# A change to a kernel

A Trainium2 kernel in Tile. Each change is traced through the code before it is run; then its result is given, and at the end why.

## The inputs

From the reference program:

~~~python
D_MODEL = 1024
BATCH = 1
SEQ = 512
DEPTH = 1
GRID_W = 64
CTX_LEN = 256
N_MIXERS = 4
EPS = 1e-6
N_MOD = 6
FNET_GROUPS = 4
FNET_GROUP_DIM = D_MODEL // FNET_GROUPS
NA_HEADS = 16
NA_HEAD_DIM = D_MODEL // NA_HEADS
NA_WIN_ROWS = 8
NA_WIN_COLS = 16
SG_CHUNK = 128
SG_GROUPS = 4
SG_DIM = D_MODEL
SG_GROUP_DIM = SG_DIM // SG_GROUPS
ATT_HEADS = 16
ATT_KV_HEADS = 4
ATT_GROUP = ATT_HEADS // ATT_KV_HEADS
ATT_HEAD_DIM = D_MODEL // ATT_HEADS
ATT_Q_BLOCK = 128
ROPE_THETA = 10000.0
FFN_DIM = 2816
FFN_CONV = 3
MIX_WIDTH = D_MODEL
RWKV_WIDTH = MIX_WIDTH // 2
POOL_WIDTH = MIX_WIDTH - RWKV_WIDTH
HEAD_SIZE = 64
N_HEADS = RWKV_WIDTH // HEAD_SIZE
D_DECAY_LORA = max(32, int(round(1.8 * RWKV_WIDTH ** 0.5 / 32)) * 32)
D_AAA_LORA = max(32, int(round(1.8 * RWKV_WIDTH ** 0.5 / 32)) * 32)
D_GATE_LORA = max(32, int(round(0.6 * RWKV_WIDTH ** 0.8 / 32)) * 32)
POOL_WINDOWS = (2, 4, 8, 16)
N_POOL_GROUPS = len(POOL_WINDOWS)
RWKV_COLS = sum(SPLIT_SIZES[:6])
def setup_inputs(seed=0):
    out = dict(first_inputs(seed))
    for name, value in second_inputs(seed + 1).items():
        if name != "x":
            out[name + "_2"] = value
    return out
def setup_inputs(seed=0):
    import zlib
    import numpy as np
    out = dict(_drawn_inputs(seed))
    spreads = {}
    factors = {'b_mod': 4.217,
     'g_norm_mix': 8.0,
     'g_norm_ffn': 7.515,
     'b_ffn_conv': 38.191,
     'w_lora_up_2': 7.835,
     'a0_2': 4.908,
     'ln_b_2': 8.0,
     'k_k_2': 3.08}
    for name, (base, spread) in spreads.items():
        noise = np.random.default_rng([zlib.crc32(name.encode()), seed]).standard_normal(out[name].shape)
        drawn = base * np.exp(spread * noise) if base else spread * noise
        out[name] = jnp.asarray(drawn.astype(out[name].dtype))
    for name, factor in factors.items():
        out[name] = (out[name] * factor).astype(out[name].dtype)
    return out
~~~

## The kernel

This version passes the check below. Parts that the changes do not touch are left out, as marked.

~~~python
import math
import numpy as np
import concourse.bass as bass
import concourse.tile as tile
from concourse import mybir
F32 = mybir.dt.float32
F32R = mybir.dt.float32r
F16 = mybir.dt.float16
AF = mybir.ActivationFunctionType
ALU = mybir.AluOpType
MULT, ADD, SUB = ALU.mult, ALU.add, ALU.subtract
P = 128
S = 512
D = 1024
KD = D // P
FF = 2816
NF = FF // P
THIRDS = ((0, 8), (8, 15), (15, 22))
NPAIR = 4
NCH = S // P
C0 = math.exp(-0.5)
FSCALE = 1.0 / math.sqrt(512.0 * 256.0)
_VEC = [
# ... lines 24 to 29 left out
_OFF = {}
# ... lines 31 to 34 left out
NV = _n
def _cols(v):
    return np.ascontiguousarray(np.reshape(v, (-1, P)).T)
def _blocks(w):
    k, m = w.shape
    return np.ascontiguousarray(w.reshape(k // P, P, m // P, P).transpose(2, 1, 0, 3)).reshape(m // P, P, k)
# ... lines 41 to 68 left out
_VP = np.concatenate([np.r_[j * P + 64:j * P + P, j * P:j * P + 64] for j in range(NPAIR)])
def _layout(inp):
# ... lines 71 to 81 left out
    def glu(g, u):
        return np.ascontiguousarray(np.stack([_blocks(g), _blocks(u)], axis=1))
# ... lines 84 to 96 left out
    parts = [w[:, 1536:1600], z64, w[:, 1600:1696], z32]
# ... lines 98 to 109 left out
    def put(name, v):
        o, n = _OFF[name]
        vec[:, o:o + n] = _cols(v)
# ... lines 113 to 121 left out
    put("nm", a["mix_norm_2"][0])
    put("n2", a["ffn2_norm_2"][0])
    put("nf", a["final_norm_2"])
    mu = a["mu_shift_2"][0]
# ... lines 126 to 136 left out
    put("gneps", np.full(P, 64e-5, f))
    sg = np.ones(P, f)
    sg[0] = -1.0
    put("sgn", sg)
    out["vec"] = vec
    out["lmat"], out["c32"], out["c16"] = _consts()
    return out
def _build(nc, tc, A, outT, tap=None):
    PSUM = bass.MemoryType.PSUM
    V, SC, G, PE = nc.vector, nc.scalar, nc.gpsimd, nc.tensor
    if tap is None:
        def tap(name, ap):
            pass
    def tt(out, a, b, op, eng=V):
        eng.tensor_tensor(out=out, in0=a, in1=b, op=op)
    def stt(out, a, s, b, op0, op1, eng=V):
        eng.scalar_tensor_tensor(out=out, in0=a, scalar=s, in1=b, op0=op0, op1=op1)
    def act(out, a, func, scale=1.0, bias=0.0):
        SC.activation(out=out, in_=a, func=func, scale=scale, bias=bias)
    pp_cm = tc.tile_pool(name="pp", bufs=1)
    pp = pp_cm.__enter__()
    wp_cm = tc.tile_pool(name="wp", bufs=2)
    wp = wp0 = wp_cm.__enter__()
    vec = pp.tile([P, NV], F32, name="vec")
    nc.sync.dma_start(out=vec, in_=A["vec"])
    def vc(name, j=0, n=1):
        o, w = _OFF[name]
        return vec[:, o + j:o + j + n]
    h = [pp.tile([P, S], F32, name=f"h{k}") for k in range(KD)]
    xh = [pp.tile([P, S], F32R, name=f"xh{k}") for k in range(KD)]
    xl = [pp.tile([P, S], F32R, name=f"xl{k}") for k in range(KD)]
    ones = pp.tile([P, P], F32, name="ones")
    V.memset(ones, 1.0)
    wsel = {"q": None, "n": 0}
    def wload(ap, n):
        wsel["n"] += 1
        wp = wp0 if wsel["q"] is None or wsel["n"] % 2 else wsel["q"]
        raw = wp.tile([P, 1024], F32, tag="raw", name="raw")
        nc.sync.dma_start(out=raw[:, :n], in_=ap)
        wh = wp.tile([P, 1024], F32R, tag="wh", name="wh")
        SC.copy(wh[:, :n], raw[:, :n])
        wl = wp.tile([P, 1024], F32R, tag="wl", name="wl")
        tt(wl[:, :n], raw[:, :n], wh[:, :n].bitcast(F32), SUB)
        return wh, wl
    def gemm(ps, w, ks, rh, rl, first, last, k0=0):
        wh, wl = w
        n = len(ks)
        for i, k in enumerate(ks):
            cs = slice((k0 + i) * P, (k0 + i + 1) * P)
            f, l = first and i == 0, last and i == n - 1
            PE.matmul(ps, wh[:, cs], rh[k], start=f, stop=False)
            PE.matmul(ps, wh[:, cs], rl[k], start=False, stop=False)
            PE.matmul(ps, wl[:, cs], rh[k], start=False, stop=l)
    def split(k, src, scale):
        act(xh[k], src, AF.Copy, scale=scale)
        stt(xl[k], src, scale, xh[k].bitcast(F32), MULT, SUB)
    class Stat:
        def __init__(self, pool, name, tags=("st_acc", "st_sq"), bufs=2):
            self.pool, self.name, self.n, self.tags, self.bufs = pool, name, 0, tags, bufs
            self.acc = pool.tile([P, S], F32, tag=tags[0], name=name + "_acc", **({} if bufs is None else {"bufs": bufs}))
            self.last = None
        def add(self, src, scale=1.0):
            if self.n == 0:
                act(self.acc, src, AF.Square, scale=scale)
            else:
                sq = self.pool.tile([P, S], F32, tag=self.tags[1], name="sq", **({} if self.bufs is None else {"bufs": self.bufs}))
                act(sq, src, AF.Square, scale=scale)
                if self.n == KD - 1:
                    self.last = sq
                else:
                    tt(self.acc, self.acc, sq, ADD, eng=G)
            self.n += 1
        def sums(self, psp, tag, bufs=None):
            ps = psp.tile([P, S], F32, tag=tag, name=self.name + "_ps", **({} if bufs is None else {"bufs": bufs}))
            PE.matmul(ps, ones, self.acc, start=True, stop=False)
            PE.matmul(ps, ones, self.last, start=False, stop=True)
            return ps
    def rstd(ps, out, tmp, scale=1.0 / D):
        act(tmp, ps, AF.Sqrt, scale=scale, bias=vc("eps"))
        V.reciprocal(out=out, in_=tmp)
    mods = {}
    cact = pp.tile([P, 8], F32, name="cact")
    def mod_steps(ci, pool, psp, ptag, pbufs, rawp):
        acc = pool.tile([P, D], F32, tag="macc", name=f"macc{ci}", bufs=2 if ci < 5 else 1)
        for k in range(KD):
            raw = rawp()
            nc.sync.dma_start(out=raw, in_=A["w_mod"][ci, k])
            if k == 0:
                act(acc, raw, AF.Copy, scale=cact[:, 0:1])
            else:
                stt(acc, raw, cact[:, k:k + 1], acc, MULT, ADD)
            yield
        m = pp.tile([P, 8], F32, name=f"mod{ci}")
        for hh in range(2):
            pm = psp.tile([P, 4, P], F32, tag=ptag, name="pm", **({} if pbufs is None else {"bufs": pbufs}))
            for j in range(4):
                cs = slice((hh * 4 + j) * P, (hh * 4 + j + 1) * P)
                PE.matmul(pm[:, j, 0:96], acc[:, cs], ones[:, 0:96], start=True, stop=True)
            tt(m[:, hh * 4:hh * 4 + 4], pm[:, :, 0], vc("b_mod", ci * 8 + hh * 4, 4), ADD)
        mods[ci] = m
        yield
    with tc.tile_pool(name="wqs", bufs=2) as wq, tc.tile_pool(name="sp", bufs=1) as sp, tc.tile_pool(name="ps0", bufs=4, space=PSUM) as psp:
        wsel["q"] = wq
        xab = sp.tile([P, 4, D], F32, name="xab")
        for i in (0, 2, 1, 3):
            nc.sync.dma_start(out=xab[:, i, :], in_=A["xab"][i])
        lm = sp.tile([P, 2, 1024], F32, name="lm")
        for i in range(2):
            nc.sync.dma_start(out=lm[:, i, :], in_=A["lmat"][i])
        act(cact, vc("c", 0, 8), AF.Silu)
        def mod_in(ci):
            return mod_steps(ci, sp, psp, "aux", 2, lambda: sp.tile([P, D], F32, tag="mraw", name="mraw", bufs=3))
        ssq = sp.tile([P, 4], F32, name="ssq")
        rs = sp.tile([P, 4], F32, name="rs")
        for i in range(4):
            junk = sp.tile([P, D], F32, tag="tb", name="junk", bufs=2)
            SC.activation(out=junk, in_=xab[:, i, :], func=AF.Square, accum_out=ssq[:, i:i + 1])
        act(rs, ssq, AF.Sqrt, scale=1.0 / D, bias=vc("eps"))
        V.reciprocal(out=rs, in_=rs)
        rsg = sp.tile([P, 1], F32, name="rsg")
        tt(rsg, rs[:, 2:3], vc("sgn"), MULT)
        xe = [sp.tile([P, D], F32, name=f"xe{i}") for i in range(2)]
        xo = [sp.tile([P, D], F32, name=f"xo{i}") for i in range(2)]
        xeo = sp.tile([P, D], F32, name="xeo")
        for i in range(2):
            tb = sp.tile([P, D], F32, tag="tb", name="tb", bufs=2)
            act(tb, xab[:, 2 + i, :], AF.Copy, scale=rs[:, 2 + i:3 + i])
            stt(xe[i], xab[:, i, :], rs[:, i:i + 1], tb, MULT, ADD)
            stt(xo[i], xab[:, i, :], rs[:, i:i + 1], tb, MULT, SUB)
            if i == 0:
                tb = sp.tile([P, D], F32, tag="tb", name="tb", bufs=2)
                act(tb, xab[:, 2, :], AF.Copy, scale=rsg)
                stt(xeo, xab[:, 0, :], rs[:, 0:1], tb, MULT, ADD)
        gs1 = sp.tile([P, 8], F32, name="gs1")
        sh1 = sp.tile([P, 8], F32, name="sh1")
        def mod_half(ci, gname, gs, sh):
            yield from mod_in(ci)
            m, hf = mods[ci], ci - 3 if ci > 2 else ci
            cs = slice(4 * hf, 4 * hf + 4)
            stt(gs[:, cs], m[:, 0:4], 1.0, vc(gname, 4 * hf, 4), ADD, MULT)
            V.tensor_copy(sh[:, cs], m[:, 4:8])
        for _ in mod_half(0, "g_mix", gs1, sh1):
            pass
        for g in range(4):
# ... lines 281 to 283 left out
            Z = []
            for t in range(2):
                ct = 2 * g + t
                cs = slice(ct * P, (ct + 1) * P)
                ps = psp.tile([P, S], F32, tag="mm", name="zps", bufs=6)
# ... lines 289 to 293 left out
                z = sp.tile([P, S], F32, tag="Z", name="Z", bufs=4)
# ... lines 295 to 297 left out
            for t in range(2):
                ct = 2 * g + t
                ps = psp.tile([P, S], F32, tag="mm", name="gps", bufs=6)
# ... lines 301 to 306 left out
                gsn = sp.tile([P, 255], F32, tag="gsn", name="gsn", bufs=2)
                SC.copy(gsn, ps[:, 257:512])
                F = sp.tile([P, S], F32, tag="F", name="F", bufs=2)
# ... lines 310 to 319 left out
        gs2 = pp.tile([P, 8], F32, name="gs2")
        sh2 = pp.tile([P, 8], F32, name="sh2")
        def later():
            yield from mod_in(2)
            yield from mod_half(3, "g_ffn", gs2, sh2)
            yield from mod_half(4, "g_ffn", gs2, sh2)
        lat = later()
        for _ in range(5):
            next(lat)
        st = Stat(sp, "s1")
        for m in range(KD):
            w = wload(A["fnet"][m], 1024)
            ps = psp.tile([P, S], F32, tag="mm", name="fps", bufs=6)
            gemm(ps, w, range(KD), xh, xl, True, True)
            for _ in range(4):
                next(lat, None)
# ... lines 336 to 339 left out
        tmp = sp.tile([P, S], F32, name="r1t")
        R = sp.tile([P, S], F32, name="r1")
        rstd(st.sums(psp, "aux", 2), R, tmp)
        for k in range(KD):
            zz = sp.tile([P, S], F32, tag="F", name="zz", bufs=2)
            tt(zz, h[k], R, MULT)
            z2 = sp.tile([P, S], F32, tag="Z", name="z2", bufs=4)
            act(z2, zz, AF.Identity, scale=gs2[:, k:k + 1], bias=sh2[:, k:k + 1])
            SC.copy(xh[k], z2)
            tt(xl[k], z2, xh[k].bitcast(F32), SUB)
            tap(f"z{k}", z2)
    def ffn(psp, fp, gu, dn, hidden, down_scale, post):
        ring = {}
        def emit_up(fs):
            ws, pss = {}, {}
            for f in fs:
                for i in range(2):
                    ws[f, i] = wload(A[gu][f, i], 1024)
                    pss[f, i] = psp.tile([P, S], F32, tag="mm", name=f"up{i}")
            if len(fs) == 1:
                steps = [range(KD)]
            else:
                steps = [range(KD - 1), [KD - 1]]
            for s in steps:
                for f in fs:
                    for i in range(2):
                        gemm(pss[f, i], ws[f, i], s, xh, xl, s[0] == 0, s[-1] == KD - 1, k0=s[0])
            for f in fs:
                hm = hidden(f, pss[f, 0], pss[f, 1])
                hh = fp.tile([P, S], F32R, tag="hmh", name="hmh", bufs=11)
                SC.copy(hh, hm)
                hl = fp.tile([P, S], F32R, tag="hml", name="hml", bufs=11)
                tt(hl, hm, hh.bitcast(F32), SUB)
                ring[f] = (hh, hl)
        nxt = 0
        for ti, (a, b) in enumerate(THIRDS):
            want = list(range(nxt, min(b + 1, NF)))
            if nxt == 0:
                emit_up(want[:2])
                want = want[2:]
            for f in want:
                emit_up([f])
            nxt = min(b + 1, NF)
            lastt = ti == len(THIRDS) - 1
            rh = {f: ring[f][0] for f in range(a, b)}
            rl = {f: ring[f][1] for f in range(a, b)}
            for m in range(KD):
                w = wload(A[dn][m, :, a * P:b * P], (b - a) * P)
                ps = psp.tile([P, S], F32, tag="mm", name="dps")
                gemm(ps, w, range(a, b), rh, rl, True, True)
                stt(h[m], ps, down_scale(m), h[m], MULT, ADD)
                if lastt:
                    post(m)
    R1 = pp.tile([P, S], F32, name="R1")
    with tc.tile_pool(name="wq0", bufs=2) as wq, tc.tile_pool(name="f0", bufs=1) as fp, tc.tile_pool(name="ps1", bufs=8, space=PSUM) as psp:
        wsel["q"] = wq
        def hidden0(f, pg, pu):
            t = fp.tile([P, S], F32, tag="cv", name="cv", bufs=2)
            act(t, pg, AF.Identity, scale=vc("cw1", f), bias=vc("cb", f))
            stt(t[:, 1:S], pg[:, 0:S - 1], vc("cw0", f), t[:, 1:S], MULT, ADD)
            stt(t[:, 0:S - 1], pg[:, 1:S], vc("cw2", f), t[:, 0:S - 1], MULT, ADD)
            s = fp.tile([P, S], F32, tag="sl", name="sl", bufs=2)
            act(s, t, AF.Silu)
            hm = fp.tile([P, S], F32, tag="hm", name="hm", bufs=2)
            tt(hm, s, pu, MULT)
            for _ in range(2):
                next(mod5, None)
            return hm
        mod5 = mod_steps(5, fp, psp, "mm", None, lambda: wq.tile([P, D], F32, tag="raw", name="mraw"))
        gfn = fp.tile([P, 8], F32, name="gfn")
        tt(gfn, vc("g_final", 0, 8), vc("n1", 0, 8), MULT)
        sa, sb = Stat(fp, "s2a"), Stat(fp, "s2b")
        def post0(m):
            split(m, h[m], gfn[:, m:m + 1])
            sa.add(h[m])
            sb.add(h[m], scale=vc("g_final", m))
        ffn(psp, fp, "gu0", "dn0", hidden0, lambda m: mods[5][:, m:m + 1], post0)
        tmp = fp.tile([P, S], F32, name="r2t")
        Ra = fp.tile([P, S], F32, name="r2a")
        rstd(sa.sums(psp, "mm"), Ra, tmp)
        Ra2 = fp.tile([P, S], F32, name="r2a2")
        tt(Ra2, Ra, Ra, MULT)
        tmp2 = fp.tile([P, S], F32, name="r2t2")
        tt(tmp2, sb.sums(psp, "mm"), Ra2, MULT)
        tmp3 = fp.tile([P, S], F32, name="r2t3")
        Rb = fp.tile([P, S], F32, name="r2b")
# ... lines 426 to 430 left out
    def glu_hidden(fp, R):
        def hidden(f, pg, pu):
            t = fp.tile([P, S], F32, tag="cv", name="cv", bufs=2)
            tt(t, pg, R, MULT)
            s = fp.tile([P, S], F32, tag="sl", name="sl", bufs=2)
            act(s, t, AF.Silu)
            u = fp.tile([P, S], F32, tag="uu", name="uu", bufs=2)
            tt(u, pu, R, MULT)
            hm = fp.tile([P, S], F32, tag="hm", name="hm", bufs=2)
            tt(hm, s, u, MULT, eng=G)
            return hm
        return hidden
    R2 = pp.tile([P, S], F32, name="R2")
    with tc.tile_pool(name="wq1", bufs=2) as wq, tc.tile_pool(name="f1", bufs=1) as fp, tc.tile_pool(name="ps2", bufs=8, space=PSUM) as psp:
        wsel["q"] = wq
        s3 = Stat(fp, "s3")
        def post1(m):
            split(m, h[m], vc("nm", m))
            s3.add(h[m])
        ffn(psp, fp, "gu1", "dn1", glu_hidden(fp, R1), lambda m: 0.5, post1)
        tmp = fp.tile([P, S], F32, name="r3t")
        rstd(s3.sums(psp, "mm"), R2, tmp)
        for k in range(KD):
            tap(f"x3_{k}", h[k])
    wsel["q"] = None
    dr_cm = tc.tile_pool(name="dr", bufs=1, space=bass.MemoryType.DRAM)
    dr = dr_cm.__enter__()
    hres = [dr.tile([P, S], F32, name=f"hres{k}") for k in range(KD)]
    for k in range(KD):
        nc.gpsimd.dma_start(out=hres[k], in_=h[k])
    with tc.tile_pool(name="rk", bufs=1) as rk, tc.tile_pool(name="ps3", bufs=1, space=PSUM) as psp:
        c32 = rk.tile([P, 704], F32, name="c32")
        nc.gpsimd.dma_start(out=c32, in_=A["c32"])
        c16 = rk.tile([P, 1024], F16, name="c16")
        nc.gpsimd.dma_start(out=c16, in_=A["c16"])
        sm = rk.tile([P, 1536], F32, name="sm")
# ... lines 467 to 471 left out
        om = rk.tile([P, 14], F32, name="om")
        o = _OFF["mu_g0"][0]
        V.tensor_scalar(out=om, in0=vec[:, o:o + 14], scalar1=-1.0, scalar2=1.0, op0=MULT, op1=ADD)
        omka = rk.tile([P, 4], F32, name="omka")
        V.tensor_scalar(out=omka, in0=vc("k_a", 0, 4), scalar1=-1.0, scalar2=1.0, op0=MULT, op1=ADD)
        Sb = [None] + [rk.tile([P, P], F32, name=f"S{i}") for i in (1, 2, 3)]
        for t in Sb[1:]:
            G.memset(t, 0.0)
        phis = [rk.tile([P, 2, P], F32, name=f"phi{i}") for i in range(2)]
        for t in phis:
            G.memset(t, 0.0)
        def T(tag, n=S, dt=F32, bufs=1):
            return rk.tile([P, n], dt, tag=tag, name=tag, bufs=bufs)
        def T4(tag, dt=F32, bufs=1):
            return rk.tile([P, NCH, P], dt, tag=tag, name=tag, bufs=bufs)
        def bank(tag):
            return psp.tile([P, S], F32, tag=tag, name=tag, bufs={"pj": 2, "mm": 4, "qq": 2}[tag])
        def ch(t):
            return t.rearrange("p (c n) -> p c n", c=NCH)
        def bc(m):
            return m.unsqueeze(1).to_broadcast([P, NCH, P])
        def mm4(ps, lhs, rhs):
            for c in range(NCH):
                PE.matmul(ps[:, c * P:(c + 1) * P], lhs(c), rhs(c), start=True, stop=True)
        def proj(mt):
            w = wload(A["win"][mt], 1024)
            ps = bank("pj")
            for k in range(KD):
                gemm(ps, w, [k], xh, xl, k == 0, k == KD - 1, k0=k)
                if k % 2:
                    yield
            return ps
        def shifted(mt, mi, tag, bufs=1):
            ps = yield from proj(mt)
            pr = T("praw", 520)
            G.memset(pr[:, 0:1], 0.0)
            tt(pr[:, 1:513], ps, R2, MULT)
            t = T("psh")
            act(t, pr[:, 0:512], AF.Copy, scale=vec[:, o + mi:o + mi + 1])
            out = T(tag, bufs=bufs)
            stt(out, pr[:, 1:513], om[:, mi:mi + 1], t, MULT, ADD)
            yield
            return out
        def lora(base, rhs, j, tag):
            ps = bank(tag)
            PE.matmul(ps, sm[:, base + j * P:base + (j + 1) * P], rhs, start=True, stop=True)
            return ps
        L = {}
        prep, mid = {}, {}
        ys = [None] * 8
        def p_stage(j):
            if j == 0:
# ... lines 524 to 527 left out
                act(L["sgm"], L["sgm"], AF.Sigmoid)
            ps = lora(0, L["th"], j, "qq")
            sg = T("sg")
            act(sg, ps, AF.Sigmoid, bias=vc("w0", j))
            ps = lora(512, L["g0"], j, "qq")
            a = T("a")
            act(a, ps, AF.Sigmoid, bias=vc("a0", j))
            yield
            cum = T("cum")
            for c in range(NCH):
                cs = slice(c * P, (c + 1) * P)
                V.tensor_tensor_scan(out=cum[:, cs], data0=ones, data1=sg[:, cs], initial=0.0, op0=MULT, op1=ADD)
            dl = rk.tile([P, NCH, 129], F32, tag="dl", name="dl")
            cumc = ch(cum)
            tt(dl[:, :, 1:129], cumc, cumc[:, :, 63:64].to_broadcast([P, NCH, P]), SUB)
            V.tensor_scalar(out=dl[:, :, 0:1], in0=cumc[:, :, 63:64], scalar1=-1.0, scalar2=None, op0=MULT)
            gm = rk.tile([P, 4], F32, tag="gm", name="gm", bufs=2)
            tt(gm[:, 0:3], dl[:, 0:3, 128], cumc[:, 1:4, 63], ADD)
            act(gm[:, 0:3], gm[:, 0:3], AF.Exp, scale=-C0)
            em = rk.tile([P, NCH, P], F32, tag="sg", name="em")
            act(em, dl[:, :, 1:129], AF.Exp, scale=C0)
            ep = dl
            act(ep, dl, AF.Exp, scale=-C0)
            yield
            k = yield from shifted(2 + 3 * j, 6 + j, "k")
            kk = T("kk")
            act(kk, k, AF.Copy, scale=vc("k_k", j))
            kq = T("cum")
            act(kq, k, AF.Square, scale=vc("k_k", j))
            ps = bank("qq")
            PE.matmul(ps, blk, kq, start=True, stop=True)
            V.tensor_scalar(out=kq, in0=ps, scalar1=1e-24, scalar2=None, op0=ALU.max)
            act(kq, kq, AF.Sqrt)
            V.reciprocal(out=kq, in_=kq)
            tt(kk, kk, kq, MULT)
            be = T("be")
            tt(be, kk, a, MULT, eng=G)
            tt(ch(be), ch(be), em, MULT, eng=G)
            kf = T("kf", bufs=2)
            act(kf, a, AF.Identity, scale=vc("k_a", j), bias=omka[:, j:j + 1])
            tt(kf, kf, k, MULT)
            ka = T("ka")
            tt(ch(ka), ch(kf), em, MULT, eng=G)
            al = kk
            tt(ch(al), ch(kk), ep[:, :, 0:128], MULT)
            yield
            r = yield from shifted(3 + 3 * j, 2 + j, "a")
# ... lines 575 to 581 left out
        def m_stage(j):
            d = prep[j]
            al, be, ka, rho, v, gm = d["al"], d["be"], d["ka"], d["rho"], d["v"], d["gm"]
            AR = rk.tile([P, NCH, 2, 2, P], F32, tag="AR", name="AR")
# ... lines 586 to 590 left out
            AQ = rk.tile([P, NCH, 2, 2, P], F32, tag="AQ", name="AQ")
            BQ = rk.tile([P, NCH, 2, 2, P], F32, tag="BQ", name="BQ")
# ... lines 593 to 614 left out
            vt, bt, kt = T("vt"), T("bt"), T("kt")
            def tokm(src, dst):
                ps = bank("mm")
                for c in range(NCH):
                    PE.transpose(ps[:, c * P:(c + 1) * P], src[:, c * P:(c + 1) * P], ident)
                if dst is not None:
                    SC.copy(dst, ps)
                else:
                    for hh in range(2):
                        q = slice(64 * hh, 64 * hh + 64)
                        SC.copy(rh[hh][:, :, q], ch(ps)[:, :, q])
            def gmat(hh):
                ps = bank("mm")
                mm4(ps, lambda c: BQ[:, c, hh, 0, :], lambda c: vt[:, c * P:(c + 1) * P])
                q = slice(64 - 64 * hh, 128 - 64 * hh)
                SC.mul(rh[hh][:, :, q], ch(ps)[:, :, q], -1.0)
# ... lines 631 to 633 left out
            for lev in range(1, 7):
# ... lines 635 to 648 left out
                for hh in range(2):
                    e = lambda t: t.rearrange("p c (n two b) -> p c n two b", two=2, b=b)
                    if lev < 6:
# ... lines 652 to 655 left out
                        ps2 = bank("mm")
                        for c in range(NCH):
                            PE.matmul(ps2[:, c * 64:(c + 1) * 64], xn[hh][:, c, :], e(TT[hh])[:, c, :, 1, :],
                                      start=True, stop=True)
                        pv = lambda t: t[:, 0:256].rearrange("p (c n b) -> p c n b", c=NCH, b=b)
                        tt(e(Tm[hh])[:, :, :, 0, :], e(Tm[hh])[:, :, :, 0, :], pv(ps), ADD)
                        tt(e(TT[hh])[:, :, :, 1, :], e(TT[hh])[:, :, :, 1, :], pv(ps2), ADD)
                    else:
                        ps2 = bank("mm")
                        mm4(ps2, lambda c: xn[hh][:, c, :], lambda c: TT[hh][:, c, :])
                        TT32[hh] = T4(f"TT32{hh}")
# ... lines 667 to 670 left out
            X = [None, None]
            for hh in range(2):
                ps = bank("mm")
                mm4(ps, lambda c: TT32[hh][:, c, :], lambda c: rh[hh][:, c, :])
                X[hh] = T4(f"X{hh}")
                SC.copy(X[hh], ch(ps))
                yield
            for it in range(1):
                rr = [None, None]
                for hh in range(2):
                    ps = bank("mm")
                    mm4(ps, lambda c: AQ[:, c, hh, 0, :], lambda c: X[hh][:, c, :])
                    rr[hh] = T4(f"rr{hh}")
                    tt(rr[hh], rh[hh], ch(ps), SUB)
                    yield
                for hh in range(2):
                    ps = bank("mm")
                    mm4(ps, lambda c: TT32[hh][:, c, :], lambda c: rr[hh][:, c, :])
                    tt(X[hh], X[hh], ch(ps), ADD)
                    yield
            y0 = T("y0", bufs=2)
            rt = rk.tile([P, 3, P], F32, tag="rt", name="rt", bufs=2)
            for hh in range(2):
                q, z = slice(64 * hh, 64 * hh + 64), slice(64 - 64 * hh, 128 - 64 * hh)
                ps = bank("mm")
                for c in range(NCH):
                    cs = slice(c * P, (c + 1) * P)
                    PE.matmul(ps[:, cs], X[hh][:, c, :], AQ[:, c, hh, 1, :], start=True, stop=False,
                              skip_group_check=True)
                    PE.matmul(ps[z, cs], vt[:, c * P + 64 - 64 * hh:c * P + 128 - 64 * hh], BQ[:, c, hh, 1, :],
                              start=False, stop=True, skip_group_check=True)
                tt(rt[q], ch(rho)[q, 1:4], ch(ps)[q, 1:4], SUB)
                SC.copy(y0[z], ps[z])
                yield
            phi = phis[j % 2]
            ps = bank("mm")
            psq = bank("mm")
            for c in (1, 2):
                for hh in range(2):
                    q = slice(64 * hh, 64 * hh + 64)
                    PE.matmul(ps[q, (c - 1) * 64:c * 64], X[hh][:, c, q], bt[:, c * P + 64 * hh:c * P + 64 * hh + 64],
                              start=True, stop=True)
            for c in range(3):
                for hh in range(2):
# ... lines 715 to 717 left out
                    PE.matmul(psq[q, c * 64:(c + 1) * 64], kt[:, kc], vt[:, c * P + 64 - 64 * hh:c * P + 128 - 64 * hh],
                              start=True, stop=False)
                    PE.matmul(psq[q, c * 64:(c + 1) * 64], bt[:, kc], X[hh][:, c, z], start=False, stop=True)
            for hh in range(2):
                q = slice(64 * hh, 64 * hh + 64)
                tt(phi[q, :, q], ident[q, q].unsqueeze(1).to_broadcast([64, 2, 64]),
                   ps[q, 0:128].rearrange("p (c n) -> p c n", c=2), SUB)
            psi = rk.tile([P, 3, 64], F32, tag="psi", name="psi", bufs=2)
            for c in range(3):
                act(psi[:, c, :], psq[:, c * 64:(c + 1) * 64], AF.Copy, scale=gm[:, c:c + 1])
            yield
            mid[j] = dict(y0=y0, rt=rt, phi=phi, psi=psi)
        def q_stage(j):
            d, e = prep[j], mid[j]
            rt, phi, psi, gm = e["rt"], e["phi"], e["psi"], d["gm"]
            yps = bank("qq")
            for c in range(3):
                ps = None
                if c > 0:
                    ps = bank("qq")
                    PE.matmul(ps[:, 0:P], phi[:, c - 1, :], Sb[c], start=True, stop=True)
                for hh in range(2):
                    q, z = slice(64 * hh, 64 * hh + 64), slice(64 - 64 * hh, 128 - 64 * hh)
                    if c == 0:
                        V.tensor_copy(Sb[1][q, z], psi[q, 0, :])
                    else:
                        stt(Sb[c + 1][q, z], ps[q, z], gm[q, c:c + 1], psi[q, c, :], MULT, ADD)
                PE.matmul(yps[:, c * P:(c + 1) * P], Sb[c + 1], rt[:, c, :], start=True, stop=True)
                yield
            y = e["y0"]
            tt(y[:, P:S], y[:, P:S], yps[:, 0:384], ADD)
            tap(f"yr{j}", y)
            ps = bank("qq")
            PE.matmul(ps, blk, y, start=True, stop=True)
            stt(y, ps, -1.0 / 64.0, y, MULT, ADD)
            yield
            yq = T("yq")
            act(yq, y, AF.Square)
            ps = bank("qq")
            PE.matmul(ps, blk, yq, start=True, stop=True)
            act(yq, ps, AF.Sqrt, scale=1.0 / 64.0, bias=vc("gneps"))
            V.reciprocal(out=yq, in_=yq)
            yield
            tt(y, y, yq, MULT)
            act(y, y, AF.Identity, scale=vc("ln_w", j), bias=vc("ln_b", j))
            brk = rk.tile([P, P], F32, tag="brk", name="brk")
            act(brk, blkx, AF.Copy, scale=vc("r_k", j))
            ps = bank("qq")
            PE.matmul(ps, brk, d["rkf"], start=True, stop=True)
            bv = T("yq")
            tt(bv, ps, d["v"], MULT)
            tt(y, y, bv, ADD, eng=G)
            yield
            ps = lora(1024, L["sgm"], j, "qq")
            yf = h[4 + j] if j < 3 else T("kk")
            tt(yf, y, ps, MULT)
            tap(f"yf{j}", yf)
            ys[j] = yf
            yield
        def pool_stage():
            wpl = wp.tile([P, 1024], F32, tag="raw", name="wpl")
            nc.sync.dma_start(out=wpl[:, 0:512], in_=A["wpool"])
            wpk = T("be")
            SC.copy(wpk, wpl[:, 0:512])
            for gi, win in enumerate((2, 4, 8, 16)):
                ps = yield from proj(14 + gi)
                cur = T("pw", 528, bufs=2)
                G.memset(cur[:, 0:16], 0.0)
                tt(cur[:, 16:528], ps, R2, MULT)
                pl = T("psh")
                G.tensor_scalar(out=pl, in0=cur[:, 16:528], scalar1=-1.0, scalar2=0.0, op0=MULT, op1=ADD)
                w = 1
                while w < win:
                    nx = T("pw", 528, bufs=2)
                    G.memset(nx[:, 0:16], 0.0)
                    tt(nx[:, 16:528], cur[:, 16:528], cur[:, 16 - w:528 - w], ADD, eng=G)
                    cur = nx
                    w *= 2
                stt(pl[:, 16:512], cur[:, 32:528], 1.0 / win, pl[:, 16:512], MULT, ADD)
                tt(cur[:, 16:32], cur[:, 16:32], cnt[:, gi * 16:gi * 16 + 16], MULT)
                tt(pl[:, 0:16], cur[:, 16:32], pl[:, 0:16], ADD)
                yield
                ps = bank("qq")
                PE.matmul(ps, wpk[:, gi * P:(gi + 1) * P], pl, start=True, stop=True)
                yf = h[gi]
                act(yf, ps, AF.Copy, scale=vc("pool_scale", gi))
                tap(f"yf{4 + gi}", yf)
                ys[4 + gi] = yf
                yield
            for k in (4, 5, 6, 7):
                ysplit(k)
                yield
        def ysplit(k):
            src = ys[k]
            SC.copy(xh[k], src)
            tt(xl[k], src, xh[k].bitcast(F32), SUB)
            m = k - 4 if k >= 4 else k + 4
            nc.gpsimd.dma_start(out=h[m], in_=hres[m])
        s4 = Stat(rk, "s4", ("sg", "cum"), None)
        def wout_stage():
            for m in range(KD - 1):
                w = wload(A["wout"][m], 1024)
                ps = bank("pj")
                for i, k in enumerate((4, 5, 6, 7, 0, 1, 2)):
                    gemm(ps, w, [k], xh, xl, i == 0, i == 6, k0=k)
                    if i % 2:
                        yield
                tt(h[m], h[m], ps, ADD)
                yield
        def wout_tail():
            w7 = wload(A["wout"][7], 1024)
            ps7 = bank("mm")
            gemm(ps7, w7, [4, 5, 6, 7], xh, xl, True, False, k0=4)
            gemm(ps7, w7, [0, 1, 2], xh, xl, False, False, k0=0)
            w = [wp.tile([P, 1024], F32R, tag=t, name="w3" + t) for t in ("wh", "wl")]
            raw = wp.tile([P, 1024], F32, tag="raw", name="raw3")
            nc.sync.dma_start(out=raw.rearrange("p (m n) -> p m n", m=8),
                              in_=A["wout"][:, :, 384:512].rearrange("m p n -> p m n"))
            SC.copy(w[0], raw)
            tt(w[1], raw, w[0].bitcast(F32), SUB)
            ysplit(3)
            for m in range(KD):
                if m < KD - 1:
                    ps = bank("mm")
                    gemm(ps, w, [3], xh, xl, True, True, k0=m)
                else:
                    ps = ps7
                    gemm(ps, w, [3], xh, xl, False, True, k0=m)
                tt(h[m], h[m], ps, ADD)
                s4.add(h[m])
            for m in (0, 1, 2, 4, 5, 6, 3, 7):
                split(m, h[m], vc("n2", m))
                tap(f"x4_{m}", h[m])
        def drive(main, *fill):
            fill = [[g, r, 0.0] for g, r in fill]
            for _ in main:
                for f in fill:
                    f[2] += f[1]
                    while f[2] >= 1.0 and f[0] is not None:
                        f[2] -= 1.0
                        if next(f[0], "end") == "end":
                            f[0] = None
            for f in fill:
                if f[0] is not None:
                    for _ in f[0]:
                        pass
        drive(p_stage(0))
        for j in range(NPAIR):
            fills = [(p_stage(j + 1) if j < 3 else pool_stage(), 0.6)]
            if j > 0:
                fills.insert(0, (q_stage(j - 1), 0.4))
            drive(m_stage(j), *fills)
        for k in (0, 1, 2):
            ysplit(k)
        drive(wout_stage(), (q_stage(3), 0.5))
        wout_tail()
        tmp = T("psh")
        rstd(s4.sums(psp, "mm", 4), R1, tmp)
    dr_cm.__exit__(None, None, None)
    with tc.tile_pool(name="wq2", bufs=2) as wq, tc.tile_pool(name="f2", bufs=1) as fp, tc.tile_pool(name="ps4", bufs=8, space=PSUM) as psp:
        wsel["q"] = wq
        s5 = Stat(fp, "s5")
        def post2(m):
            s5.add(h[m])
        ffn(psp, fp, "gu2", "dn2", glu_hidden(fp, R1), lambda m: 0.5, post2)
        tmp = fp.tile([P, S], F32, name="r5t")
        R5 = fp.tile([P, S], F32, name="r5")
        rstd(s5.sums(psp, "mm"), R5, tmp)
        for k in range(KD):
            ot = fp.tile([P, S], F32, tag="ot", name="ot", bufs=8)
            stt(ot, h[k], vc("nf", k), R5, MULT, MULT)
            eng = nc.sync if k % 2 == 0 else nc.scalar
            eng.dma_start(out=outT[k], in_=ot)
    wp_cm.__exit__(None, None, None)
    pp_cm.__exit__(None, None, None)
def kernel(**inputs):
    import concourse.bacc as bacc
    from concourse.bass_utils import run_bass_kernel_spmd
    arrays = _layout(inputs)
    nc = bacc.Bacc("TRN2", target_bir_lowering=False, num_devices=1)
    A = {k: nc.dram_tensor("in_" + k, v.shape, mybir.dt.from_np(v.dtype), kind="ExternalInput").ap()
         for k, v in arrays.items()}
    outT = nc.dram_tensor("out_0", (KD, P, S), F32, kind="ExternalOutput").ap()
    with tile.TileContext(nc) as tc:
        _build(nc, tc, A, outT)
    r = run_bass_kernel_spmd(nc, [{"in_" + k: v for k, v in arrays.items()}], core_ids=[0])
    got = r.results[0]["out_0"]
    return np.ascontiguousarray(np.reshape(got, (D, S)).T)[None]
~~~

## The check

Each version is built for the chip and then run in the instruction-level simulator with its race detector on. The run must end, and the outputs must be finite and agree with the reference within bounds. A version can fail by a data race, a semaphore race, a deadlock, NaN or inf, wrong values, a read of memory that it has not written, or a refusal by the build. The simulator fills memory that was never written with NaN and refuses most reads of bytes that still belong to an earlier tile. Tile gives a tile its slot at its first write; tiles of one tag take their slots in the order in which the code first writes them, while other ready work may be reordered; a deadlock over slots is found when the kernel is built.

## Change 1, to the kernel above

~~~diff
--- before.py
+++ after.py
@@ -155,7 +155,7 @@
         SC.activation(out=out, in_=a, func=func, scale=scale, bias=bias)
     pp_cm = tc.tile_pool(name="pp", bufs=1)
     pp = pp_cm.__enter__()
-    wp_cm = tc.tile_pool(name="wp", bufs=2)
+    wp_cm = tc.tile_pool(name="wp", bufs=3)
     wp = wp0 = wp_cm.__enter__()
     vec = pp.tile([P, NV], F32, name="vec")
     nc.sync.dma_start(out=vec, in_=A["vec"])
@@ -235,8 +235,7 @@
             tt(m[:, hh * 4:hh * 4 + 4], pm[:, :, 0], vc("b_mod", ci * 8 + hh * 4, 4), ADD)
         mods[ci] = m
         yield
-    with tc.tile_pool(name="wqs", bufs=2) as wq, tc.tile_pool(name="sp", bufs=1) as sp, tc.tile_pool(name="ps0", bufs=4, space=PSUM) as psp:
-        wsel["q"] = wq
+    with tc.tile_pool(name="sp", bufs=1) as sp, tc.tile_pool(name="ps0", bufs=4, space=PSUM) as psp:
         xab = sp.tile([P, 4, D], F32, name="xab")
         for i in (0, 2, 1, 3):
             nc.sync.dma_start(out=xab[:, i, :], in_=A["xab"][i])
@@ -356,10 +355,7 @@
                 for i in range(2):
                     ws[f, i] = wload(A[gu][f, i], 1024)
                     pss[f, i] = psp.tile([P, S], F32, tag="mm", name=f"up{i}")
-            if len(fs) == 1:
-                steps = [range(KD)]
-            else:
-                steps = [range(KD - 1), [KD - 1]]
+            steps = [[k] for k in range(KD)] if fs[0] == 0 else [range(KD)]
             for s in steps:
                 for f in fs:
                     for i in range(2):
@@ -375,8 +371,8 @@
         for ti, (a, b) in enumerate(THIRDS):
             want = list(range(nxt, min(b + 1, NF)))
             if nxt == 0:
-                emit_up(want[:2])
-                want = want[2:]
+                emit_up(want[:1])
+                want = want[1:]
             for f in want:
                 emit_up([f])
             nxt = min(b + 1, NF)
@@ -477,7 +473,7 @@
         Sb = [None] + [rk.tile([P, P], F32, name=f"S{i}") for i in (1, 2, 3)]
         for t in Sb[1:]:
             G.memset(t, 0.0)
-        phis = [rk.tile([P, 2, P], F32, name=f"phi{i}") for i in range(2)]
+        phis = [rk.tile([P, 2, P], F32, name="phi")]
         for t in phis:
             G.memset(t, 0.0)
         def T(tag, n=S, dt=F32, bufs=1):
@@ -503,7 +499,7 @@
             return ps
         def shifted(mt, mi, tag, bufs=1):
             ps = yield from proj(mt)
-            pr = T("praw", 520)
+            pr = T("praw", 528)
             G.memset(pr[:, 0:1], 0.0)
             tt(pr[:, 1:513], ps, R2, MULT)
             t = T("psh")
@@ -537,7 +533,7 @@
             for c in range(NCH):
                 cs = slice(c * P, (c + 1) * P)
                 V.tensor_tensor_scan(out=cum[:, cs], data0=ones, data1=sg[:, cs], initial=0.0, op0=MULT, op1=ADD)
-            dl = rk.tile([P, NCH, 129], F32, tag="dl", name="dl")
+            dl = T("dl", 528)[:, 0:516].rearrange("p (c n) -> p c n", c=NCH)
             cumc = ch(cum)
             tt(dl[:, :, 1:129], cumc, cumc[:, :, 63:64].to_broadcast([P, NCH, P]), SUB)
             V.tensor_scalar(out=dl[:, :, 0:1], in0=cumc[:, :, 63:64], scalar1=-1.0, scalar2=None, op0=MULT)
@@ -688,8 +684,8 @@
                     mm4(ps, lambda c: TT32[hh][:, c, :], lambda c: rr[hh][:, c, :])
                     tt(X[hh], X[hh], ch(ps), ADD)
                     yield
-            y0 = T("y0", bufs=2)
-            rt = rk.tile([P, 3, P], F32, tag="rt", name="rt", bufs=2)
+            y0 = T("y0")
+            rt = rk.tile([P, 3, P], F32, tag="rt", name="rt")
             for hh in range(2):
                 q, z = slice(64 * hh, 64 * hh + 64), slice(64 - 64 * hh, 128 - 64 * hh)
                 ps = bank("mm")
@@ -702,7 +698,7 @@
                 tt(rt[q], ch(rho)[q, 1:4], ch(ps)[q, 1:4], SUB)
                 SC.copy(y0[z], ps[z])
                 yield
-            phi = phis[j % 2]
+            phi = phis[0]
             ps = bank("mm")
             psq = bank("mm")
             for c in (1, 2):
@@ -722,7 +718,7 @@
                 q = slice(64 * hh, 64 * hh + 64)
                 tt(phi[q, :, q], ident[q, q].unsqueeze(1).to_broadcast([64, 2, 64]),
                    ps[q, 0:128].rearrange("p (c n) -> p c n", c=2), SUB)
-            psi = rk.tile([P, 3, 64], F32, tag="psi", name="psi", bufs=2)
+            psi = rk.tile([P, 3, 64], F32, tag="psi", name="psi")
             for c in range(3):
                 act(psi[:, c, :], psq[:, c * 64:(c + 1) * 64], AF.Copy, scale=gm[:, c:c + 1])
             yield
@@ -781,14 +777,14 @@
             SC.copy(wpk, wpl[:, 0:512])
             for gi, win in enumerate((2, 4, 8, 16)):
                 ps = yield from proj(14 + gi)
-                cur = T("pw", 528, bufs=2)
+                cur = T("praw", 528)
                 G.memset(cur[:, 0:16], 0.0)
                 tt(cur[:, 16:528], ps, R2, MULT)
                 pl = T("psh")
                 G.tensor_scalar(out=pl, in0=cur[:, 16:528], scalar1=-1.0, scalar2=0.0, op0=MULT, op1=ADD)
                 w = 1
                 while w < win:
-                    nx = T("pw", 528, bufs=2)
+                    nx = T("dl" if w in (1, 4) else "praw", 528)
                     G.memset(nx[:, 0:16], 0.0)
                     tt(nx[:, 16:528], cur[:, 16:528], cur[:, 16 - w:528 - w], ADD, eng=G)
                     cur = nx
@@ -809,45 +805,55 @@
                 yield
         def ysplit(k):
             src = ys[k]
-            SC.copy(xh[k], src)
-            tt(xl[k], src, xh[k].bitcast(F32), SUB)
+            if k >= 4:
+                yh[k], yl[k] = xh[k - 4], xl[k - 4]
+            else:
+                yh[k] = T(("be", "ka", "k", "kk")[k], dt=F32R)
+                yl[k] = T(("sg", "cum", "a", "psh")[k], dt=F32R)
+            SC.copy(yh[k], src)
+            tt(yl[k], src, yh[k].bitcast(F32), SUB)
             m = k - 4 if k >= 4 else k + 4
             nc.gpsimd.dma_start(out=h[m], in_=hres[m])
-        s4 = Stat(rk, "s4", ("sg", "cum"), None)
+        yh, yl = {}, {}
+        def wcat(parts):
+            raw = wp.tile([P, 1024], F32, tag="raw", name="wraw")
+            n = 0
+            for ap, shape in parts:
+                w = int(np.prod(shape))
+                nc.sync.dma_start(out=raw[:, n:n + w].rearrange("p (m n) -> p m n", m=shape[0]), in_=ap)
+                n += w
+            wh = wp.tile([P, 1024], F32R, tag="wh", name="wh")
+            SC.copy(wh[:, :n], raw[:, :n])
+            wl = wp.tile([P, 1024], F32R, tag="wl", name="wl")
+            tt(wl[:, :n], raw[:, :n], wh[:, :n].bitcast(F32), SUB)
+            return wh, wl
+        W = A["wout"]
+        acc = {}
         def wout_stage():
-            for m in range(KD - 1):
-                w = wload(A["wout"][m], 1024)
-                ps = bank("pj")
+            for m in range(6):
+                w = wload(W[m], 1024)
+                acc[m] = bank("mm" if m < 4 else "pj")
                 for i, k in enumerate((4, 5, 6, 7, 0, 1, 2)):
-                    gemm(ps, w, [k], xh, xl, i == 0, i == 6, k0=k)
-                    if i % 2:
-                        yield
-                tt(h[m], h[m], ps, ADD)
-                yield
+                    gemm(acc[m], w, [k], yh, yl, i == 0, False, k0=k)
+                    yield
         def wout_tail():
-            w7 = wload(A["wout"][7], 1024)
-            ps7 = bank("mm")
-            gemm(ps7, w7, [4, 5, 6, 7], xh, xl, True, False, k0=4)
-            gemm(ps7, w7, [0, 1, 2], xh, xl, False, False, k0=0)
-            w = [wp.tile([P, 1024], F32R, tag=t, name="w3" + t) for t in ("wh", "wl")]
-            raw = wp.tile([P, 1024], F32, tag="raw", name="raw3")
-            nc.sync.dma_start(out=raw.rearrange("p (m n) -> p m n", m=8),
-                              in_=A["wout"][:, :, 384:512].rearrange("m p n -> p m n"))
-            SC.copy(w[0], raw)
-            tt(w[1], raw, w[0].bitcast(F32), SUB)
-            ysplit(3)
+            w = wcat([(W[6:8, :, 512:1024].rearrange("m p n -> p m n"), (2, 512))])
+            w3 = wcat([(W[0:6, :, 384:512].rearrange("m p n -> p m n"), (6, 128))])
+            w67 = wcat([(W[6:8, :, 0:512].rearrange("m p n -> p m n"), (2, 512))])
+            for m in (6, 7):
+                acc[m] = bank("qq")
+                gemm(acc[m], w, [4, 5, 6, 7], yh, yl, True, False, k0=4 * (m - 6))
+            s4 = Stat(rk, "s4", ("rho", "v"), 2)
             for m in range(KD):
-                if m < KD - 1:
-                    ps = bank("mm")
-                    gemm(ps, w, [3], xh, xl, True, True, k0=m)
+                if m < 6:
+                    gemm(acc[m], w3, [3], yh, yl, False, True, k0=m)
                 else:
-                    ps = ps7
-                    gemm(ps, w, [3], xh, xl, False, True, k0=m)
-                tt(h[m], h[m], ps, ADD)
+                    gemm(acc[m], w67, [0, 1, 2, 3], yh, yl, False, True, k0=4 * (m - 6))
+                tt(h[m], h[m], acc[m], ADD)
+                split(m, h[m], vc("n2", m))
                 s4.add(h[m])
-            for m in (0, 1, 2, 4, 5, 6, 3, 7):
-                split(m, h[m], vc("n2", m))
                 tap(f"x4_{m}", h[m])
+            rstd(s4.sums(psp, "mm", 4), R1, R1)
         def drive(main, *fill):
             fill = [[g, r, 0.0] for g, r in fill]
             for _ in main:
@@ -870,9 +876,8 @@
         for k in (0, 1, 2):
             ysplit(k)
         drive(wout_stage(), (q_stage(3), 0.5))
+        ysplit(3)
         wout_tail()
-        tmp = T("psh")
-        rstd(s4.sums(psp, "mm", 4), R1, tmp)
     dr_cm.__exit__(None, None, None)
     with tc.tile_pool(name="wq2", bufs=2) as wq, tc.tile_pool(name="f2", bufs=1) as fp, tc.tile_pool(name="ps4", bufs=8, space=PSUM) as psp:
         wsel["q"] = wq
~~~

### Trace

1. The hunks in order.
 - `wp` goes from `bufs=2` to `bufs=3` (tags raw, wh, wl, 4096 B each).
 - Pool `wqs` goes, and with it `wsel["q"] = wq` in the first phase.
 - `emit_up` gets new `steps`, and the first call takes one f instead of two.
 - `phis` holds one tile. `praw` goes from 520 to 528 columns. `dl` becomes a view of `T("dl", 528)`.
 - `y0`, `rt` and `psi` drop to one slot, and `phi = phis[0]`.
 - `pool_stage` replaces tag `pw` by `praw` and `dl`.
 - `ysplit` writes `yh`/`yl`: xh/xl 0..3 for k>=4, tiles of tags be, ka, k, kk and sg, cum, a, psh for k<4.
 - `wcat`, `W` and `acc` are new. `wout_stage` leaves six sums open in PSUM, and `wout_tail` is rewritten with `s4` on tags rho and v.
 - `ysplit(3)` moves before `wout_tail`, and the final `rstd` uses R1 as its own temporary.

2. Space. In the last phase f2 holds hmh 22528, hml 22528, cv/sl/uu/hm 16384, st_acc and st_sq 8192, r5t and r5 4096, ot 16384, which is 90112 B. wp has 36864 and wq2 24576. In pp, h, xh and xl have 49152, R1 and R2 4096, ones 512, plus vec and small tiles of roughly 1.5 KiB. The sum is near 202 KiB against about 208 KiB in the Trainium skill's SBUF page. For rk, wp adds 12288, and phi, y0, rt, psi and pw give back 1024+2048+1536+768+4224 = 9600, less 64 for the wider praw and dl (slots padded to 32 B), so the phase grows by 2752 B. The rk total cannot be formed because tiles in m_stage and p_stage are left out. This stays open, with no evidence of a refusal.

3. First phase. With `wsel["q"]` None, `wload` takes `wp0` every time. Each weight set is used by one gemm and released, so three rotating slots serve `fnet[0..7]`. Nothing else there reads `wq`: `mod_in` takes raw from `sp`. Closed.

4. `emit_up([0])`: steps are [0], [1], ..., [7]. `s[0] == 0` gives start only at k=0, `s[-1] == KD - 1` gives stop only at k=7, and `k0=s[0]` picks the right 128 columns. For f=1, `[range(KD)]` covers all. `want[1:]` then runs f=1..8. Complete and in bounds.

5. One `phi` tile: can m_stage(j) overwrite it before q_stage(j-1) reads it, in code order? q_stage reads phi on its second and third `next`. At rate 0.4 the third comes by main's eighth yield. The printed yields before the phi write are two for X, two for rr, two for the correction and two in the y0 loop: eight, even with every left-out yield uncounted. `drive` runs the fills after that eighth yield and before the phi write. Blocks outside `phi[q, :, q]` stay zero. Closed by the count.

6. `rt` and `psi` are read on the same first three nexts. rt's first write has six printed yields before it, or 2 nexts, plus unseen yields in the level loop. `y0` is read until q_stage's seventh next, about 18 yields. If the count were short, the new tile's first write would wait for readers written later, which do not need that new tile, so other ready work could pass. The left-out yields decide the margin, and no failure is shown.

7. `dl` as view: 4*129 = 516 <= 528, and the slices stay as before. `pool_stage`, win=16: praw, then dl (w=1), praw (w=2), dl (w=4), praw (w=8). At each new tile the previous one of that tag has had its last read in earlier instructions: `pl` and the w=1 add for the first praw, the w=2 add for dl. Source and destination always differ in tag, so no instruction waits on itself. This is the test that every one-slot tag needs.

8. `ysplit(4..7)` writes xh[0..3] and xl[0..3]. All four `proj(14+gi)` are earlier in code, and p_stage(3) was drained before. `yh` and `yl` are assigned before the first `drive`. Closed.

9. `ysplit(0..2)`: sources are `h[4]`, `h[5]`, `h[6]`. Destinations are be/sg, ka/cum, k/a. Their older tiles (`wpk` in be, prep[3] in ka) have their reads in m_stage(3) and pool_stage, both drained by then. q_stage(3) as printed takes only `yq`, `brk`, `kk` and qq banks. No self-reference.

10. `ysplit(3)`: what is its source? The unchanged line in q_stage is `yf = h[4 + j] if j < 3 else T("kk")`, then `tt(yf, y, ps, MULT)` and `ys[j] = yf`. So `ys[3]` is a tile of tag kk. The new destination is `T(("be", "ka", "k", "kk")[k], dt=F32R)` with k=3, also tag kk. T has `bufs=1`, and the printed kk calls (`kk = T("kk")`, `T("kk")`) pass no other value. Dtype does not split a tag: slots are shared by tag, and both tiles are 2048 B.

11. Followed to the slot: after q_stage(3), the single kk slot belongs to `ys[3]`. `SC.copy(yh[3], src)` is the first write of the new kk tile, so it needs that slot. The slot is freed once all accessors of `ys[3]` are done, and these include this very copy, which reads `src`, and the following `tt(yl[3], src, yh[3].bitcast(F32), SUB)`, which also needs the copy's result. The copy waits for a release that waits for the copy. No reordering of other work helps. The earlier code wrote `xh[3]`, a fixed tile of pp, so it had no such loop.

12. Could another slot for kk exist? No printed line asks for more buffers under that tag. The cycle stands on the printed lines.

13. The rest, briefly. PSUM: acc 0..3 hold four mm, 4 and 5 two pj, 6 and 7 two qq, eight banks in all. q_stage(3) needs its two qq banks before 6 and 7 take them, and the sums take an mm bank after acc[0] is read. `wcat`: w, w3 and w67 are three live sets in three slots, with 1024, 768 and 1024 columns, and `k0=4*(m-6)` and `k0=m` index them rightly. `split(m)` overwrites xh[0..3] only after the [4,5,6,7] gemms in code, and the later gemms read yh[0..3]. `rstd(..., R1, R1)` is an in-place reciprocal over the same elements. `s4` takes tags rho and v, whose printed last readers come earlier. No fault found.

14. Weighing: the self-wait over the one kk slot in `ysplit(3)` is certain on every schedule and is found when slots are assigned, before any run. The unknown rk total is only a possible refusal. The forecast is a deadlock reported by the build.

Verdict before the run: it deadlocks (chance of passing: 4 in 100).

### Result

The version deadlocked.

~~~text
DeadlockException: Deadlock detected!
Tile kk_8744 (needed by I-8746, InstTensorCopy from kernel.py::813) is waiting for a slot of tag 'kk' (without tag= or offset=, a tile's tag is its name) of pool 'rk' (bufs=1); all of that tag's slots are held by kk_8630.
Tile wh_8975 (needed by I-8976, InstTensorCopy from kernel.py::177) is waiting for a slot of tag 'wh' (without tag= or offset=, a tile's tag is its name) of pool 'wp' (bufs=3); all of that tag's slots are held by wh_8757, wh_8763, wh_8901.
Tile raw_9195 (needed by I-9196, InstDMACopy from kernel.py::175) is waiting for a slot of tag 'raw' (without tag= or offset=, a tile's tag is its name) of pool 'wp' (bufs=3); all of that tag's slots are held by raw_8973, raw_9047, raw_9121.
If the tiles on a line above must be live at the same time, raise bufs= for their tag or give some of them another tag.
  line 906, in kernel: with tile.TileContext(nc) as tc:
~~~

## Trying a fix

Steps 10 and 11 found it. `kk_8744` is `yh[3]`, needed by the copy I-8746 at line 813; `kk_8630`, in the only `kk` slot, is `ys[3]`, that copy's source. A repair must supply another tag; `yq` is last read in q_stage(3) before `ys[3]` is written.

~~~diff
--- before.py
+++ after.py
@@ -809,5 +809,5 @@
                 yh[k], yl[k] = xh[k - 4], xl[k - 4]
             else:
-                yh[k] = T(("be", "ka", "k", "kk")[k], dt=F32R)
+                yh[k] = T(("be", "ka", "k", "yq")[k], dt=F32R)
                 yl[k] = T(("sg", "cum", "a", "psh")[k], dt=F32R)
             SC.copy(yh[k], src)
~~~

The `yq` slot is released after `tt(y, y, bv, ADD, eng=G)`, which does not need `yh[3]`, so the copy can run. The `wh` and `raw` waits belong to later weight loads whose gemms need the stalled splits, and should clear with it. The tag already has 2048 B, so no space is added. What could still show is a wrong value or a race that the build's refusal hid, for instance in the new PSUM sums; the trace found none. Chance of passing: 88 in 100.

The patched version passed the check.

The run confirms that `yq` as the tag of `yh[3]` ends the wait and that the `wh` and `raw` waits went with it; the patched version was not run on a chip. It cures the fault. It adds no order: the last read of the old `yq` tile, `tt(y, y, bv, ADD, eng=G)`, already comes before the write of `ys[3]`. Nothing of the change is given up, and no other printed place needs mending. The try says that a repair must supply another tag, which is too strict: a second slot for `kk`, if the space allows it, or a fixed destination would also break this wait.

## Why change 1 failed

A tile's slot is freed only after its last accessor, and a new tile of that tag needs the slot at its first write. That is Tile's own rule; the single slot comes from the default `bufs=1` of `T`. A copy out of the tile that holds the only slot therefore cannot be the first write of the next one. Before the change, `SC.copy(xh[k], src)` wrote a fixed tile of `pp`, which needs no new slot.

On a chip. The build stops while the instructions are being ordered, so no program exists and nothing reaches a chip.

The trace in hindsight. The forecast was right, and steps 10 and 11 decided it.

Step 12's doubt about another kk slot is settled by "(bufs=1)" in the message. Step 2's sums recount: 90112 B for f2, and 9600 - 64 against 12288 gives 2752 B. The patched version keeps these sizes, so the open rk total is settled as fitting. Step 6 left the margin of `y0`, `rt` and `psi` open because it rested on left-out lines; the patched version keeps one slot for each and passes, which settles that too.

To carry over. When an in-place or fixed destination is replaced by a tile of a one-slot tag, trace the source back through every branch to its own tag. The first write of the next tile can never get the slot if it reads the tile that holds it, or if any other accessor of that tile must come after that write; this holds for any instruction, not only for a copy.
